# A change to a kernel

A Trainium2 kernel in Tile. Each change is traced through the code before it is run; then its result is given, and at the end why.

## The inputs

From the reference program:

~~~python
D_MODEL = 2048
BATCH = 1
SEQ = 256
DEPTH = 2
GRID_W = 64
CTX_LEN = 256
EPS = 1e-6
NA_HEADS = 16
NA_HEAD_DIM = 128
NA_WIDTH = NA_HEADS * NA_HEAD_DIM
NA_KH = 8
NA_KW = 16
SSD_HEAD_DIM = 64
SSD_WIDTH = D_MODEL
SSD_HEADS = SSD_WIDTH // SSD_HEAD_DIM
SSD_GROUPS = 8
SSD_HPG = SSD_HEADS // SSD_GROUPS
SSD_STATE = 128
SSD_CONV = 5
SSD_CHUNK = 128
SSD_XBC = SSD_WIDTH + 2 * SSD_GROUPS * SSD_STATE
SC_WIDTH = D_MODEL
SC_CONV = 3
MIX_WIDTH = NA_WIDTH + SSD_WIDTH
COL_Q = 0
COL_GATE_A = COL_Q + NA_WIDTH
COL_Z = COL_GATE_A + NA_WIDTH
COL_K = COL_Z + SSD_WIDTH
COL_V = COL_K + NA_WIDTH
COL_XBC = COL_V + NA_WIDTH
COL_DT = COL_XBC + SSD_XBC
EVEN_IN = COL_DT + 2 * SSD_HEADS
ODD_IN = 4 * SC_WIDTH
N_EVEN = (DEPTH + 1) // 2
N_ODD = DEPTH // 2
kernel_name = 'hybrid_natten_ssd_shortconv_dit'
_drawn_inputs = setup_inputs
def setup_inputs(seed: int = 0) -> dict:
    key = jax.random.key(seed)
    ks = jax.random.split(key, 21)
    nrm = jax.random.normal
    dt0 = jnp.exp(jax.random.uniform(ks[11], (N_EVEN, 2, SSD_HEADS), minval=float(np.log(1e-3)), maxval=float(np.log(1e-1))))
    return {
        'x': nrm(ks[0], (BATCH, SEQ, D_MODEL), jnp.float32),
        'c': nrm(ks[1], (BATCH, D_MODEL), jnp.float32),
        'ctx': nrm(ks[2], (BATCH, CTX_LEN, D_MODEL), jnp.float32),
        'c_ctx': nrm(ks[3], (D_MODEL,), jnp.float32),
        'ada_w': nrm(ks[4], (DEPTH, D_MODEL, 3 * D_MODEL), jnp.float32) * (0.5 * D_MODEL ** -0.5),
        'ada_b': nrm(ks[5], (DEPTH, 3 * D_MODEL), jnp.float32) * 0.02,
        'norm_g': 1.0 + 0.05 * nrm(ks[6], (DEPTH, D_MODEL), jnp.float32),
        'na_ssd_w_in': nrm(ks[7], (N_EVEN, D_MODEL, EVEN_IN), jnp.float32) * D_MODEL ** -0.5,
        'ssd_conv_w': nrm(ks[8], (N_EVEN, SSD_CONV, SSD_XBC), jnp.float32) * SSD_CONV ** -0.5,
        'ssd_conv_b': nrm(ks[9], (N_EVEN, SSD_XBC), jnp.float32) * 0.02,
        'ssd_a_log': jnp.log(jax.random.uniform(ks[10], (N_EVEN, 2, SSD_HEADS), minval=1.0, maxval=16.0)),
        'ssd_dt_bias': dt0 + jnp.log(-jnp.expm1(-dt0)),
        'ssd_d': 1.0 + 0.1 * nrm(ks[12], (N_EVEN, SSD_HEADS), jnp.float32),
        'ssd_norm_g': 1.0 + 0.05 * nrm(ks[13], (N_EVEN, SSD_WIDTH), jnp.float32),
        'q_norm_g': 1.0 + 0.05 * nrm(ks[14], (N_EVEN, NA_HEAD_DIM), jnp.float32),
        'k_norm_g': 1.0 + 0.05 * nrm(ks[15], (N_EVEN, NA_HEAD_DIM), jnp.float32),
        'na_rpb': nrm(ks[16], (N_EVEN, NA_HEADS, 2 * NA_KH - 1, 2 * NA_KW - 1), jnp.float32) * 0.1,
        'na_ssd_w_out': nrm(ks[17], (N_EVEN, MIX_WIDTH, D_MODEL), jnp.float32) * MIX_WIDTH ** -0.5,
        'sc_w_in': nrm(ks[18], (N_ODD, D_MODEL, ODD_IN), jnp.float32) * D_MODEL ** -0.5,
        'sc_conv_w': nrm(ks[19], (N_ODD, SC_CONV, SC_WIDTH), jnp.float32) * SC_CONV ** -0.5,
        'sc_w_out': nrm(ks[20], (N_ODD, SC_WIDTH, D_MODEL), jnp.float32) * SC_WIDTH ** -0.5,
    }
def setup_inputs(seed=0):
    import zlib
    import numpy as np
    out = dict(_drawn_inputs(seed))
    spreads = {}
    factors = {'ctx': 3.036,
     'ssd_conv_b': 8.0,
     'ssd_d': 7.602,
     'ssd_norm_g': 4.706,
     'q_norm_g': 8.0,
     'k_norm_g': 8.0,
     'na_rpb': 64.0}
    for name, (base, spread) in spreads.items():
        noise = np.random.default_rng([zlib.crc32(name.encode()), seed]).standard_normal(out[name].shape)
        drawn = base * np.exp(spread * noise) if base else spread * noise
        out[name] = jnp.asarray(drawn.astype(out[name].dtype))
    for name, factor in factors.items():
        out[name] = (out[name] * factor).astype(out[name].dtype)
    return out
~~~

## The kernel

This version passes the check below. Parts that the changes do not touch are left out, as marked.

~~~python
from collections import defaultdict, deque
from contextlib import ExitStack
import concourse.bass as bass
import concourse.tile as tile
from concourse import mybir
from concourse._compat import with_exitstack
F32 = mybir.dt.float32
F32R = mybir.dt.float32r
AF = mybir.ActivationFunctionType
ALU = mybir.AluOpType
AX = mybir.AxisListType
D = 2048
KB = 16
EPS = 1e-6
COL_Q, COL_G, COL_Z, COL_K, COL_V, COL_X = 0, 2048, 4096, 6144, 8192, 10240
COL_B, COL_C, COL_DT = 12288, 13312, 14336
_off = {}
_n = 0
for _name, _w in (("c", 16), ("cc", 16), ("g0", 16), ("ab0", 48), ("g1", 16), ("ab1", 48), ("cw", 160), ("cb", 32),
                  ("sg", 16), ("qg", 1), ("kg", 1), ("scw", 48), ("dtb", 1), ("alog", 1), ("dcol", 16)):
    _off[_name] = (_n, _n + _w)
    _n += _w
NSMALL, NFIRST = _n, 96
_coff = {}
_n = 0
for _name, _w in (("ident", 128), ("sel", 2), ("mhalf", 32), ("strip", 640), ("mask", 64)):
    _coff[_name] = (_n, _n + _w)
    _n += _w
NCONST, CFIRST = _n, 162
class Plan:
    NAMES = {"PE": "PE", "DVE": "DVE", "Activation": "ACT", "Pool": "POOL", "SP": "SP"}
    RATE = 270.0
    def __init__(self):
        self.t = dict.fromkeys(("PE", "DVE", "ACT", "POOL", "SP"), 0.0)
        self.w, self.r, self.last = defaultdict(float), defaultdict(float), defaultdict(float)
        self.dma = 0.0
        self.pool = (0.0, 0.0)
    def keys(self, ap):
        a, n = ap.ap, ap.tensor.name
        if type(ap.tensor).__name__ == "Tile" and not n.startswith("dram"):
            lo = ap.offset % a[0][0] if a[0][0] else ap.offset
            hi = lo + sum(abs(s) * (c - 1) for s, c in a[1:])
            return [(n, u) for u in range(lo // 128, hi // 128 + 1)]
        if n.startswith("in_") or n.startswith("out_"):
            return []
        hi = ap.offset + sum(abs(s) * (c - 1) for s, c in a)
        return [(n, u) for u in range(ap.offset // 256, hi // 256 + 1)]
    def ready(self, aps):
        return max((self.w[k] for a in aps for k in self.keys(a)), default=0.0)
    @staticmethod
    def size(a):
        n = 1
        for _, c in a.ap[1:]:
            n *= c
        return n
# ... lines 56 to 78 left out
    def psum(aps):
        return any(a.tensor.name.startswith("bank") for a in aps)
    def add(self, b):
        i = b.ins
        e, op = self.NAMES[str(i.engine).split(".")[-1]], i.opcode
        ins = [x.bass_ap for x in i.ins if hasattr(x, "bass_ap")]
        outs = [x.bass_ap for x in i.outs if hasattr(x, "bass_ap")]
        ki, ko = [k for a in ins for k in self.keys(a)], [k for a in outs for k in self.keys(a)]
        s = self.t[e]
        for k in ki:
            s = max(s, self.w[k] + 60)
        for k in ko:
            s = max(s, 0.0 if e == "PE" else self.w[k] + 60, self.r[k] + 60)
        if op == "DMACopy":
            n = 4
            for _, c in outs[0].ap:
                n *= c
            self.t[e] = s + 450
            if e == "SP":
                self.dma = max(self.dma, s + 1000) + n / self.RATE
                done = free = self.dma + 1000
            else:
                done = free = max(self.dma, s + 1000) + n / self.RATE + 2500
        else:
            d, lat = self.cost(e, op, i, ins, outs)
            if e == "DVE" and not self.psum(ins + outs) and self.pool[0] <= s < self.pool[1]:
                s = self.pool[1]
            if e == "POOL":
                self.pool = (s, s + d)
            self.t[e] = s + d
            free, done = s + d, s + d + lat
        for k in ki:
            self.r[k] = max(self.r[k], free)
            self.last[k[0]] = max(self.last[k[0]], free)
        for k in ko:
            self.w[k] = done
            self.last[k[0]] = max(self.last[k[0]], done)
        return b
class Task:
    def __init__(self, gen, tmps=0, halves=0):
        self.gen, self.tmps, self.halves, self.cond, self.on = gen, tmps, halves, None, False
@with_exitstack
def kernel_body(ctx: ExitStack, tc, x, cx, ada_w, ada_b, w_in, w_out, sc_in, sc_out, rpb, small, const,
                       strict, rows, out):
    nc = tc.nc
    PS = bass.MemoryType.PSUM
    sb = ctx.enter_context(tc.tile_pool(name="sb", bufs=1))
    pj = ctx.enter_context(tc.tile_pool(name="pj", bufs=1, space=PS))
    dr = ctx.enter_context(tc.tile_pool(name="dr", bufs=1, space=bass.MemoryType.DRAM))
    ctx.enter_context(tc.manual_schedule())
    V, S, G, T, DMA = nc.vector, nc.scalar, nc.gpsimd, nc.tensor, nc.sync
    DMA2 = nc.scalar
    plan = Plan()
    E = plan.add
    def st(shape, tag, dt=F32, name=None):
        return sb.tile(list(shape), dt, tag=tag, name=name or tag, bufs=1)
    def drt(shape, name):
        return dr.tile(list(shape), F32, name="dram_" + name)
    NTMP, NHALF, NRAW, NW = 10, 9, 5, 3
    free_t = [st([128, 512], f"tmp{k}") for k in range(NTMP)]
    free_h = [st([128, 256], f"half{k}") for k in range(NHALF)]
    free_b = [pj.tile([128, 512], F32, tag=f"bank{k}", name=f"bank{k}", bufs=1) for k in range(8)]
    free_r = [st([128, 1024], f"raw{k}") for k in range(NRAW)]
    WH = [st([128, 1024], f"wH{k}", F32R) for k in range(NW)]
    WL = [st([128, 1024], f"wL{k}", F32R) for k in range(NW)]
    KT, QT, Vt, gt = st([128, 4, 512], "KT", F32R), st([128, 4, 256], "QT", F32R), st([128, 4, 512], "Vt"), st([128, 4, 256], "gt")
    KL, QL = st([128, 4, 512], "KL", F32R), st([128, 4, 256], "QL", F32R)
    sz, xtm, yi = st([128, 4, 256], "sz"), st([128, 2, 512], "xtm"), st([128, 4, 256], "yi")
    PT = [st([128, 4, 256], f"PT{k}") for k in range(2)]
    spare = [t.rearrange("p a b -> p (a b)") for t in (PT[0], PT[1], xtm, yi)]
    free_r += spare
    spare_names = {t.tensor.name for t in spare}
    def take(pool):
        b = min(pool, key=lambda a: plan.last[a.tensor.name])
        pool[:] = [a for a in pool if a is not b]
        return b
    tmp, half, raw_ = (lambda: take(free_t)), (lambda: take(free_h)), (lambda: take(free_r))
    two = lambda ap: ap.rearrange("p (a b) -> p a b", a=2)
    four = lambda ap: ap.rearrange("p (a b) -> p a b", a=4)
    def mm(o, l, r, start, stop):
        E(T.matmul(o, l, r, start=start, stop=stop, skip_group_check=True))
    def turn(o, i):
        k = i.shape[0]
        E(T.transpose(o, i, ident if k == 128 else ident[:k, :k]))
    urgent, side, back = [], [], []
    got = set()
    HOR = ((urgent, 4500.0), (side, 2500.0), (back, 1500.0))
    budget = [NTMP, NHALF]
    reserve = [0]
    def spawn(q, gen, tmps=0, halves=0):
        q.append(Task(gen, tmps, halves))
    def cap(task, tmps, halves):
        budget[0] += task.tmps - tmps
        budget[1] += task.halves - halves
        task.tmps, task.halves = tmps, halves
    def begin(task):
        if task.on:
            return True
        if task.tmps > budget[0] or task.halves > budget[1]:
            return False
        budget[0] -= task.tmps
        budget[1] -= task.halves
        task.on = True
        run(None, task)
        return True
    def run(q, task):
        while True:
            try:
                task.cond = next(task.gen)
            except StopIteration:
                cap(task, 0, 0)
                task.cond = "end"
                return
            if task.cond[0] != "cap":
                return
            cap(task, *task.cond[1:])
    def grow(task):
        _, t, h = task.cond
        if t - task.tmps > budget[0] or h - task.halves > budget[1]:
            return False
        cap(task, t, h)
        return True
    def may(task, hor, isurg):
        eng, aps, nb = task.cond
# ... lines 203 to 225 left out
    def sweep(q):
        q[:] = [t for t in q if t.cond != "end"]
    hold = [False]
    halfsplit = []
    def pump():
        splits_try()
        again = True
        while again:
            again = False
            for q, hor in HOR[:2] if hold[0] else HOR:
# ... lines 236 to 247 left out
                if again:
                    break
    def force(ok, qs=(urgent, side)):
        pump()
        while not ok():
            best = None
            for q in qs:
                for task in list(q):
# ... lines 256 to 260 left out
                    eng, f, nb = task.cond
                    if eng in ("if", "grow"):
                        if not (f() if eng == "if" else f - task.tmps <= budget[0] and nb - task.halves <= budget[1]):
                            continue
                        when_ = 0.0
                    else:
                        if len(free_b) < nb:
                            continue
                        when_ = max(plan.t["ACT" if eng == "AQ" else eng], plan.ready(f))
                    if best is None or when_ < best[0]:
                        best = (when_, q, task)
            if best is None:
                raise RuntimeError("nothing to emit: " + str([(k, t.on, t.cond if t.cond is None else t.cond[0],
                                   t.gen.__name__) for k, q in enumerate((urgent, side, back)) for t in q]) + str(budget)
                                   + str(len(free_b)))
            if best[2].cond[0] == "grow":
                grow(best[2])
            run(best[1], best[2])
            sweep(best[1])
            pump()
    def banks(n):
        force(lambda: len(free_b) >= n)
        return [take(free_b) for _ in range(n)]
    def bank():
        return take(free_b)
    def give(pool, *bs):
        pool.extend(bs)
    W_ = lambda eng, *aps, nb=0: (eng, aps, nb)
    when = lambda f: ("if", f, 0)
    sm = st([128, NSMALL], "small")
    E(DMA.dma_start(sm[:, :NFIRST], small[:, :NFIRST]))
    cs_ = st([128, NCONST], "const")
    E(DMA.dma_start(cs_[:, :CFIRST], const[:, :CFIRST]))
    P_ = lambda n: sm[:, _off[n][0]:_off[n][1]]
    C_ = lambda n: cs_[:, _coff[n][0]:_coff[n][1]]
    ident, strip, mask, mhalf = C_("ident"), C_("strip"), C_("mask"), C_("mhalf")
    U, ONES, L = strip[:, 128:256], strip[:, 256:384], strip[:, 384:512]
    loads, wq = deque(), deque()
    pos = dict(load=0, split=0, use=0)
    RAW, HL = {}, {}
    onload = {}
    later = deque()
    started = [False]
    ngem = [0]
    def issue():
        while (loads or later) and (free_r or (loads and callable(loads[0]))):
            if loads and callable(loads[0]):
                loads.popleft()()
                continue
            if later and (not loads or (ngem[0] < loads[0][7] and len(RAW) - ngem[0] >= 5 - loads[0][7])):
                kind, key, w, r0, nb, c0, n = later.popleft()
                ngem[0] += 1
# ... lines 313 to 322 left out
    def weight(w, r0, nb, c0, n):
        loads.append(("w", nw[0], w, r0, nb, c0, n, room[0]))
        nw[0] += 1
    lows = deque()
    def split():
        k = pos["split"]
        raw, v = RAW.pop(k)
        nb, n = v.shape[1], v.shape[2]
        if n == 64:
            while lows:
                low_part()
            W = WH[k % NW].rearrange("p (b c) -> p b c", b=nb)
# ... lines 335 to 341 left out
        H = WH[k % NW][:, :nb * n].rearrange("p (b c) -> p b c", b=nb)
# ... lines 343 to 346 left out
    def low_part():
        k, H, Lo, v, raw = lows.popleft()
        E(V.tensor_tensor(out=Lo, in0=v, in1=H.bitcast(F32), op=ALU.subtract))
        HL[k] = (H, Lo)
        give_raw(raw)
        issue()
    def lows_try():
        while lows and not hold[0] and plan.ready([lows[0][1]]) <= max(plan.t["PE"], plan.t["DVE"]) + 200:
            low_part()
# ... lines 356 to 359 left out
        def rest():
            E(V.tensor_tensor(out=Lo[:, b], in0=v[:, b], in1=H[:, b].bitcast(F32), op=ALU.subtract))
            if b:
                RAW.pop(0)
                HL[0] = (H, Lo)
                pos["split"] += 1
                give_raw(raw)
                issue()
        halfsplit.append(rest)
    def splits_try():
        if hold[0]:
            return
        lows_try()
        while pos["split"] < pos["use"] + NW and pos["split"] in RAW:
            if plan.ready([RAW[pos["split"]][1]]) > max(plan.t["PE"], plan.t["ACT"]) + 300:
                return
            split()
            lows_try()
    def use(ahead=0):
        k = pos["use"] + ahead
        while pos["split"] <= k:
            while pos["split"] not in RAW:
                issue()
                if pos["split"] not in RAW:
                    force(lambda: pos["split"] in RAW, (urgent, side, back))
            split()
        while k not in HL:
            low_part()
        splits_try()
        return HL.pop(k)
    def used():
        pos["use"] += 1
        splits_try()
    def q_ada(j, *parts):
        for part, base in ((0, 2048), (1, 0)):
            if parts and part not in parts:
                continue
            for q in range(4):
                loads.append(("a", ("ada", j, part, q), ada_w[0], q * 512, 4, base + j * 256, 256, 2))
    def q_proj(w, c0, nc_, rows=D):
        room[0] = 2 if w is w_in and c0 >= COL_K else 1
        nb = 1024 // nc_
        for r0 in range(0, rows, nb * 128):
            weight(w, r0, nb, c0, nc_)
    def give_raw(raw):
        if not (spare_names and started[0] and raw.tensor.name in spare_names):
            free_r.append(raw)
    def later_loads():
        started[0] = True
        free_r[:] = [a for a in free_r if a.tensor.name not in spare_names]
        for n in range(16):
            lay = 0 if n < 4 else 1
            c0 = 4096 + n * 512 if n < 4 else (n - 4) * 512
            for k in range(8):
                later.append(("g", ("gem", n, k), ada_w[lay], k * 256, 2, c0, 512))
    CK, CV, CQ, CG = (lambda a: COL_K + a * 512), (lambda a: COL_V + a * 512), (lambda a: a * 512), (lambda a: COL_G + a * 512)
# ... lines 416 to 419 left out
    E(V.scalar_tensor_tensor(out=cth, in0=cth, scalar=1.0, in1=sm[:, 0:32], op0=ALU.add, op1=ALU.mult))
    csil = st([128, 32], "csil")
    E(V.tensor_scalar(out=csil, in0=cth, scalar1=0.5, scalar2=None, op0=ALU.mult))
    E(V.tensor_copy(cpad[:, :, 0], csil[:, 0:16]))
    E(V.tensor_copy(cpad[:, :, 1], csil[:, 16:32]))
    def w_seg(j, *cs):
        for c in cs:
            weight(w_in, j * 256, 2, c(0), 512)
# ... lines 428 to 456 left out
        for ip in order:
# ... lines 458 to 465 left out
    def rstd(o, s, n, eps, w):
        E(V.tensor_scalar(out=o, in0=s, scalar1=1.0 / n, scalar2=eps, op0=ALU.mult, op1=ALU.add))
        E(G.tensor_tensor(out=o, in0=o, in1=mhalf[:, :w], op=ALU.pow))
    XS = {}
    ssq = st([128, 16], "ssq")
    def x_load(t):
        src = x if t < 2 else cx
        r0 = (t % 2) * 128
        for q in range(4):
            xt = st([128, 512], f"hH{4 * t + q}", name=f"xs{4 * t + q}")
            E(DMA.dma_start(xt, src[r0:r0 + 128, q * 512:(q + 1) * 512]))
            XS[4 * t + q] = xt
# ... lines 478 to 481 left out
    E(V.tensor_scalar(out=bs1, in0=P_("ab0")[:, 16:32], scalar1=1.0, scalar2=None, op0=ALU.add))
# ... lines 483 to 497 left out
        E(V.tensor_reduce(out=rx[:, t:t + 1], in_=ssq[:, 4 * t:4 * t + 4], axis=AX.X, op=ALU.add))
# ... lines 499 to 520 left out
    def x_gen(c):
        ts = (2 * c, 2 * c + 1)
        for t in ts:
            yield from x_norm(t)
            if c:
                yield from x_pair(0, (t,))
        for k2 in range(c, KB // 2):
            yield from x_pair(k2, ts)
    hH, hL = [None] * KB, [None] * KB
    def mm_act(ps, actH, actL, H, Lo, first, last):
        for t in range(len(ps)):
            tt = slice(t * 128, (t + 1) * 128)
            o = ps[t][:, :H.shape[-1]]
            mm(o, actH[:, tt], H, first, False)
            mm(o, actH[:, tt], Lo, False, False)
            mm(o, actL[:, tt], H, False, last)
            pump()
    def mm_ws(ps, actH, actL, H, Lo, n, first, last):
        for b in range(H.shape[-1] // 128):
            bb = slice(b * 128, (b + 1) * 128)
            if n == 512:
                o, f = ps[b], first
            else:
                o, f = ps[b // 2][:, (b % 2) * 256:(b % 2) * 256 + 256], first and b % 2 == 0
            mm(o, H[:, bb], actH[:, :n], f, False)
            mm(o, H[:, bb], actL[:, :n], False, False)
            mm(o, Lo[:, bb], actH[:, :n], False, last)
            if n == 512 or b % 2:
                pump()
    def mm_both(ps, act, H, Lo, first, last):
        for b, o in enumerate(ps):
            bb = slice(b * 128, (b + 1) * 128)
            mm(o, H[:, bb], act, first, False)
            mm(o[:, :256], Lo[:, bb], act[:, :256], False, last)
            if b % 2:
                pump()
    def chunk(kb0, kind, ps, first, last, lhs=None):
        H, Lo = use()
        nb = H.shape[1]
# ... lines 560 to 570 left out
    free_rows = [0]
    def proj(nc_, kind, ps, nxt, leave=False):
        nb = 1024 // nc_
        for kb in range(0, KB, nb):
            if kb + 2 * nb >= KB:
                reserve[0] = nxt
            chunk(kb, kind, ps, kb == 0, kb + nb >= KB)
            if leave:
                free_rows[0] = kb + nb
        reserve[0] = 0
# ... lines 581 to 649 left out
    bias = [st([128, 3, 256], f"bias{k}") for k in range(2)]
# ... lines 651 to 654 left out
    def part_gen(j, key, t, o, p):
        yield when(lambda: j == 0 or ("part", j - 1, key, t) in got)
        yield W_("ACT" if j == 0 else "DVE", p)
        if j == 0:
            E(S.copy(o, p))
        else:
            E(V.tensor_tensor(out=o, in0=o, in1=p, op=ALU.add))
        give(free_b, p)
        got.add(("part", j, key, t))
# ... lines 664 to 718 left out
    def rows_(j, key, t, ps, HLo, first, last):
        for k in range(2):
            kb = 2 * j + k
            tt = slice(t * 128, (t + 1) * 128)
            mm(ps, hH[kb][:, tt], HLo[0][:, k], first and k == 0, False)
            mm(ps, hL[kb][:, tt], HLo[0][:, k], False, False)
            mm(ps, hH[kb][:, tt], HLo[1][:, k], False, last and k == 1)
            pump()
    pars = {"K": parK, "V": parV}
    def kv(j, key, t, HLo):
        ps, = banks(1)
        rows_(j, key, t, ps, HLo, True, True)
        spawn(urgent, part_gen(j, key, t, pars[key][t], ps))
    def b_part(j):
        H, Lo = use()
        for k in range(2):
            mm_ws(psB0, hH[2 * j + k], hL[2 * j + k], H[:, k], Lo[:, k], 512, j == 0 and k == 0, j == 7 and k == 1)
        used()
    for j in range(8):
# ... lines 738 to 761 left out
        else:
# ... lines 763 to 770 left out
            b_part(j)
    force(lambda: all(("part", 7, key, t) in got for key in "KV" for t in range(4)), (urgent,))
    got.add(("V", 0))
    cwh = st([128, 160], "cwh")
    E(V.tensor_scalar(out=cwh, in0=P_("cw"), scalar1=0.5, scalar2=None, op0=ALU.mult))
    cbh = st([128, 32], "cbh")
    E(V.tensor_scalar(out=cbh, in0=P_("cb"), scalar1=0.5, scalar2=None, op0=ALU.mult))
    scwh = st([128, 48], "scwh")
    E(V.tensor_scalar(out=scwh, in0=P_("scw"), scalar1=0.5, scalar2=None, op0=ALU.mult))
    gqk = st([128, 1], "gqk")
    E(V.scalar_tensor_tensor(out=gqk, in0=P_("qg"), scalar=float(128 ** -0.5), in1=P_("kg"), op0=ALU.mult, op1=ALU.mult))
    rpbs = drt([16, 64, 320], "rpbs")
    E(DMA.dma_start(rpbs, bass.AP(tensor=rpb.tensor, offset=76, ap=[[465, 16], [0, 64], [1, 320]])))
    dcol = P_("dcol")
    for b_ in bias:
        E(G.memset(b_[:, 2, :], 0.0))
    mixd = drt([32, 128, 256], "mixd")
    def put_mix(i, o):
        yield W_("AQ", o)
        E(DMA2.dma_start(mixd[i], o))
        give(free_h, o)
        written.add(i)
    written = set()
    attn = [0]
    def kq_gen(key, a, ps, nt, stat, dst, low, banked):
        for t in range(nt):
            yield W_("ACT", ps[t])
            jk = tmp()
            for h in range(4):
                E(S.activation(jk[:, h * 128:h * 128 + 128], ps[t][:, h * 128:h * 128 + 128], AF.Square,
                               accum_out=stat[:, 4 * t + h:4 * t + h + 1]))
            give(free_t, jk)
        yield W_("DVE", stat)
        rstd(stat[:, :4 * nt], stat[:, :4 * nt], 128, EPS, 4 * nt)
        kns = {}
        def norm(t):
            kn = kns[t] = tmp()
            E(V.tensor_tensor(out=four(kn), in0=ps[t].rearrange("p (h d) -> p h d", h=4),
                              in1=stat[:, 4 * t:4 * t + 4].unsqueeze(2).to_broadcast([128, 4, 128]), op=ALU.mult))
            if banked:
                give(free_b, ps[t])
        for t in range(nt):
            yield W_("DVE", stat)
            norm(t)
        yield when(lambda: not (attn[0] < 8 * (a if key else 0)))
        for t in range(nt):
            yield W_("PE", kns[t], nb=1)
            pt = bank()
            for h in range(4):
                turn(pt[:, h * 128:(h + 1) * 128], kns[t][:, h * 128:(h + 1) * 128])
            o = slice(t * 128, (t + 1) * 128)
            yield W_("ACT", pt)
            if key == "K":
                give(free_t, kns[t])
                E(S.copy(dst[:, :, o], four(pt)))
                yield W_("DVE", dst[:, :, o])
                E(V.tensor_tensor(out=low[:, :, o], in0=four(pt), in1=dst[:, :, o].bitcast(F32), op=ALU.subtract))
            else:
                E(S.mul(dst[:, :, o], four(pt), gqk))
                yield W_("DVE", dst[:, :, o])
                E(V.scalar_tensor_tensor(out=low[:, :, o], in0=four(pt), scalar=gqk, in1=dst[:, :, o].bitcast(F32),
                                         op0=ALU.mult, op1=ALU.subtract))
                give(free_t, kns[t])
            give(free_b, pt)
        got.add((key, a))
    def v_gen(a, ps):
        yield when(lambda: not (attn[0] < 8 * a))
        for t in range(4):
            yield W_("ACT", ps[t])
            E(S.copy(Vt[:, t, :], ps[t]))
            give(free_b, ps[t])
        got.add(("V", a))
    def silu2_gen(key, a, ps, dst, ok):
        yield when(lambda: ok())
        for b in range(2):
            yield W_("ACT", ps[b])
            th = tmp()
            E(S.activation(th, ps[b], AF.Tanh, scale=0.5))
            yield W_("DVE", th)
            E(V.scalar_tensor_tensor(out=dst[:, 2 * b:2 * b + 2, :].rearrange("p b c -> p (b c)"), in0=th, scalar=1.0,
                                     in1=ps[b], op0=ALU.add, op1=ALU.mult))
            give(free_t, th)
            give(free_b, ps[b])
        got.add((key, a))
    b0 = rpbs[0, :, :]
    s4s = [st([128, 8], f"s4_{k}") for k in range(4)]
    def head_gen(a, h):
        hd = 4 * a + h
        bt, s4, P = bias[hd % 2], s4s[hd % 4], PT[hd % 2]
        yield when(lambda: hd < 2 or ("pv", hd - 2) in got)
        yield W_("SP")
        for r in range(4):
            E(DMA.dma_start(bt[64 * (r % 2):64 * (r % 2) + 64, r // 2, :].rearrange("p (a b) -> p a b", a=4),
                            bass.AP(tensor=b0.tensor, offset=b0.offset + hd * 64 * 320 + (7 - r) * 31 - 61,
                                    ap=[[319, 64], [31, 4], [1, 64]])))
        yield W_("DVE", bt)
        bv = bt[:, 0:2, :].rearrange("p q (r c) -> p (q r) c", c=64)
        E(V.tensor_tensor(out=bv, in0=bv, in1=mask.unsqueeze(1).to_broadcast([128, 8, 64]), op=ALU.add))
        sps = {}
        def score(qt):
            ps = bank()
            o = slice(qt * 128, (qt + 1) * 128)
            mm(ps, QT[:, h, o], KT[:, h, :], True, False)
            mm(ps, QT[:, h, o], KL[:, h, :], False, False)
            mm(ps, QL[:, h, o], KT[:, h, :], False, True)
            return ps
        def top(qt, ps):
            sp = sps[qt] = tmp()
            E(V.tensor_tensor_reduce(out=two(sp), in0=two(ps), in1=bt[:, 1:3, :] if qt else bt[:, 0::2, :], scale=1.0,
                                     scalar=-3.0e38, op0=ALU.add, op1=ALU.max, accum_out=s4[:, qt:qt + 1]))
            give(free_b, ps)
            E(V.tensor_scalar(out=s4[:, 2 + qt:3 + qt], in0=s4[:, qt:qt + 1], scalar1=-1.0, scalar2=None, op0=ALU.mult))
            yield W_("ACT", sp, s4)
            E(S.activation(sp, sp, AF.Exp, bias=s4[:, 2 + qt:3 + qt], scale=1.0, accum_out=s4[:, 4 + qt:5 + qt]))
        def scale_(qt):
            sp = sps[qt]
            E(V.reciprocal(s4[:, 6 + qt:7 + qt], s4[:, 4 + qt:5 + qt]))
            E(V.tensor_scalar(out=sp, in0=sp, scalar1=s4[:, 6 + qt:7 + qt], scalar2=0.5, op0=ALU.mult, op1=ALU.mult))
        def trans(qt):
            pt = bank()
            for kt in range(4):
                turn(pt[:, kt * 128:(kt + 1) * 128], sps[qt][:, kt * 128:(kt + 1) * 128])
            give(free_t, sps[qt])
            return pt
        yield when(lambda: ("K", a) in got and ("Q", a) in got)
        yield ("grow", 2, 0)
        yield W_("PE", KL[:, h, :], QL[:, h, :], nb=1)
        p0 = score(0)
        yield W_("DVE", p0)
        yield from top(0, p0)
        yield W_("PE", nb=1)
        p1 = score(1)
        yield W_("DVE", p1)
        yield from top(1, p1)
        yield W_("DVE", sps[0])
        scale_(0)
        yield W_("DVE", sps[1])
        scale_(1)
        for qt in range(2):
            yield W_("PE", sps[qt], nb=1)
            pt = trans(qt)
            yield W_("ACT", pt)
            E(S.copy(P[:, :, qt * 128:(qt + 1) * 128], four(pt)))
            give(free_b, pt)
        yield ("cap", 0, 0)
        yield when(lambda: ("V", a) in got and ("G", a) in got)
        yield ("grow", 0, 1)
        yield W_("PE", P, Vt, nb=1)
        po = bank()
        for kt in range(4):
            mm(po[:, :256], Vt[:, kt, h * 128:(h + 1) * 128], P[:, kt, :], kt == 0, kt == 3)
        got.add(("pv", hd))
        yield W_("DVE", po)
        o = half()
        E(V.tensor_tensor(out=o, in0=po[:, :256], in1=gt[:, h, :], op=ALU.mult))
        give(free_b, po)
        attn[0] += 2
        yield from put_mix(hd, o)
    dtl, csl, wst, wl = st([128, 2, 64], "dtl"), st([128, 2, 64], "csl"), st([128, 2, 64], "wst"), st([128, 64], "wl")
    ncs, ebc = st([128, 2, 64], "ncs"), st([128, 64], "ebc")
    csr, exr = drt([64, 256], "csr"), drt([64, 256], "exr")
    def dt_gen(ps):
        f, b = slice(0, 32), slice(32, 64)
        per = lambda ap: ap.unsqueeze(1).to_broadcast([128, 4, 64])
        tt, rw = tmp(), half()
        E(DMA.dma_start(rw[:, :128], rows[0].partition_broadcast(128)))
        yield W_("ACT", ps)
        E(S.copy(tt, ps))
        give(free_b, ps)
        yield W_("PE", tt, nb=1)
        pt = bank()
# ... lines 942 to 946 left out
        e, s = tt[:, :256], tt[:, 256:]
        v4 = four(vm)
        p4 = four(pt)
        E(S.copy(v4, p4[:, :, 64:]))
        yield W_("DVE", vm)
        E(V.tensor_tensor(out=v4, in0=p4[:, :, :64], in1=v4, op=ALU.add))
        give(free_b, pt)
        E(V.tensor_tensor(out=v4, in0=v4, in1=per(rw[:, :64]), op=ALU.add))
# ... lines 955 to 957 left out
        E(S.activation(e, e, AF.Exp, scale=-1.0))
        yield W_("DVE", tt)
        E(V.tensor_scalar(out=s, in0=e, scalar1=2.0, scalar2=None, op0=ALU.add))
        E(V.reciprocal(s, s))
        yield W_("DVE", tt)
        E(V.tensor_tensor(out=s, in0=s, in1=e, op=ALU.mult))
        E(V.tensor_tensor(out=s2, in0=s, in1=s, op=ALU.mult))
        E(V.tensor_scalar(out=e, in0=s2, scalar1=1.0 / 17, scalar2=None, op0=ALU.mult))
# ... lines 966 to 969 left out
        E(V.scalar_tensor_tensor(out=e, in0=e, scalar=1.0, in1=s, op0=ALU.add, op1=ALU.mult))
        E(V.tensor_scalar(out=vf, in0=vf, scalar1=0.0, scalar2=None, op0=ALU.max))
        E(V.scalar_tensor_tensor(out=vf, in0=e, scalar=2.0, in1=vf, op0=ALU.mult, op1=ALU.add))
        E(V.scalar_tensor_tensor(out=four(s2m), in0=v4, scalar=-1.0, in1=per(rw[:, 64:128]), op0=ALU.mult, op1=ALU.mult))
# ... lines 974 to 994 left out
        E(V.tensor_scalar(out=ncs, in0=csl, scalar1=-1.0, scalar2=None, op0=ALU.mult))
# ... lines 996 to 999 left out
        E(V.tensor_tensor(out=wl[:, f], in0=wl[:, f], in1=dtm[:, 0, f], op=ALU.mult))
        E(V.tensor_tensor(out=wl[:, b], in0=wl[:, b], in1=dtm[:, 1, b], op=ALU.mult))
        E(V.tensor_tensor(out=wst, in0=wst, in1=dtm[:, 2:4, :], op=ALU.mult))
# ... lines 1003 to 1021 left out
        E(S.activation(acc_, p3, AF.Identity, bias=cbh[:, ch:ch + 1], scale=cwh[:, 64 + ch:64 + ch + 1]))
# ... lines 1023 to 1032 left out
    def conv_end(acc_, th, o):
        E(V.scalar_tensor_tensor(out=o, in0=th, scalar=1.0, in1=acc_, op0=ALU.add, op1=ALU.mult))
# ... lines 1035 to 1062 left out
    def make_c(s, ps):
        yield when(lambda: not (ssd_done[0] < 2 * s))
        for i in range(2):
            ac, th = half(), half()
            c3, t3 = ac.rearrange("p (s t) -> p s t", s=1), th.rearrange("p (s t) -> p s t", s=1)
            yield from conv(ps[:, i * 256:(i + 1) * 256], 24 + 2 * s + i, 1, c3, t3)
            conv_end(c3, t3, Cl[:, i:i + 1, :])
            give(free_h, ac, th)
        give(free_b, ps)
        got.add(("C", s))
# ... lines 1073 to 1154 left out
    def group_gen(s, gi):
# ... lines 1156 to 1162 left out
        CB = tmp()
# ... lines 1164 to 1210 left out
        py = bank()
# ... lines 1212 to 1232 left out
        E(V.tensor_tensor(out=sqs[0], in0=sqs[0], in1=sqs[1], op=ALU.add))
# ... lines 1234 to 1243 left out
        E(V.tensor_scalar(out=r2, in0=pst[:, 0:2], scalar1=1.0 / 256, scalar2=4 * EPS, op0=ALU.mult, op1=ALU.add))
        give(free_b, pst)
        E(G.tensor_tensor(out=r2, in0=r2, in1=mhalf[:, :2], op=ALU.pow))
# ... lines 1247 to 1268 left out
    def do_g(a, nxt):
        psG = banks(2)
        proj(512, 256, psG, nxt)
        spawn(urgent, silu2_gen("G", a, psG, gt, lambda: attn[0] >= 8 * a and (a or ("K", 0) in got)), 1)
    def do_ssd(s, nxt):
        if s:
            psB = banks(2)
            proj(256, 512, psB, 1)
            spawn(urgent, make_b(s, psB), 3)
        psC, = banks(1)
        proj(256, 256, [psC], 4)
        spawn(urgent, make_c(s, psC), 0, 2)
        psX = banks(4)
        proj(512, 512, psX, 2)
        for gi in range(2):
            spawn(urgent, make_x(s, gi, psX[2 * gi:2 * gi + 2]), 3)
        psZ = banks(2)
        proj(512, 256, psZ, nxt)
        spawn(urgent, silu2_gen("Z", s, psZ, sz, lambda: ssd_done[0] >= 2 * s and ("K", 0) in got), 1)
        for gi in range(2):
            spawn(side, group_gen(s, gi), 4, 4)
# ... lines 1290 to 1294 left out
    for k in range(2):
        W, _ = use()
        for kb in range(8 * k, 8 * k + 8):
            mm(psD, W[:, kb - 8 * k], hH[kb], kb == 0, False)
            mm(psD, W[:, kb - 8 * k], hL[kb], False, kb == KB - 1)
            pump()
        used()
    spawn(urgent, dt_gen(psD), 1, 3)
    do_ssd(0, 2)
    def do_qk(a, nxt):
        psQ = banks(2)
        proj(512, "act", psQ, 4)
        spawn(urgent, kq_gen("Q", a, psQ, 2, statq, QT, QL, True), 2)
        psK = banks(4)
        proj(512, "act", psK, nxt)
        spawn(urgent, kq_gen("K", a, psK, 4, statk, KT, KL, True), 4)
        for h in range(4):
            spawn(side, head_gen(a, h))
    def do_gv(a, nxt):
        do_g(a, 4)
        psV = banks(4)
        proj(512, "act", psV, nxt, a == 3)
        spawn(urgent, v_gen(a, psV))
    for a in range(1, 3):
        do_qk(a, 2)
        do_gv(a, 2)
        do_ssd(a, 2)
    do_qk(3, 2)
    do_ssd(3, 2)
    mH = [None] * 32
    def mix_gen(ip):
        yield when(lambda: 2 * ip in written and 2 * ip + 1 in written and free_rows[0] > (2 * ip + 1) % 16)
        yield W_("AQ", mixd[2 * ip:2 * ip + 2])
        mx = tmp()
        m3 = two(mx)
        E(DMA2.dma_start(m3, mixd[2 * ip:2 * ip + 2].rearrange("b p c -> p b c")))
        yield W_("ACT", mx)
        for j in range(2):
            i = 2 * ip + j
            hl = st([128, 2, 256], f"hH{i}" if i < 16 else f"hL{i - 16}", F32R, name=f"mix{i}")
            E(S.copy(hl[:, 0], m3[:, j]))
            E(V.tensor_tensor(out=hl[:, 1], in0=m3[:, j], in1=hl[:, 0].bitcast(F32), op=ALU.subtract))
            mH[i] = hl
        give(free_t, mx)
    def mixes(k):
        for ip in order[k::3]:
            yield from mix_gen(ip)
    for k in range(3):
        spawn(urgent, mixes(k), 1)
    do_gv(3, 4)
    done = []
# ... lines 1346 to 1348 left out
    at = [0]
    def res_gen(k, c0, ps):
        cols = slice(c0, c0 + 512)
        yield when(lambda: n_back[0] >= 3)
        yield W_("SP", mrow[0:1])
        g2 = []
        for t in range(2):
            yield when(lambda: at[0] >= 9 + 3 * t or k in passed)
            gb, xr = tmp(), tmp()
            E(DMA.dma_start(gb, mrow[0, cols].partition_broadcast(128)))
            E(DMA.dma_start(xr, x[t * 128:(t + 1) * 128, cols]))
            g2.append((gb, xr))
        for t in range(2):
            gb, xr = g2[t]
            yield when(lambda: x1 and (k in passed or ("rows", k, t) in got))
            yield W_("DVE", ps[t], gb)
            E(V.tensor_tensor(out=gb, in0=ps[t], in1=gb, op=ALU.mult))
# ... lines 1366 to 1368 left out
            if t:
                got.add(("x1", k))
            yield W_("ACT", x1[t][:, cols])
            E(S.activation(xr, x1[t][:, cols], AF.Square, accum_out=ss1[:, t, k:k + 1]))
            give(free_t, gb, xr)
            got.add(("sq", k, t))
        done.append(k)
    A1 = st([128, KB], "A1")
    S1 = M1[:, 0]
    r1 = st([128, 2], "r1")
    h1 = {}
    rb1 = []
    late = [PT[0][:, k, :] for k in range(4)] + [PT[1][:, k, :] for k in range(4)] + \
        [xtm[:, k // 2, (k % 2) * 256:(k % 2) * 256 + 256] for k in range(4)] + [yi[:, k, :] for k in range(4)]
    held = {}
    def turn_gen():
        yield when(lambda: n_back[0] >= 11.5 and attn[0] == 32 and ssd_done[0] == 8)
        E(V.scalar_tensor_tensor(out=A1, in0=M1[:, 1], scalar=1.0, in1=P_("g1"), op0=ALU.add, op1=ALU.mult))
        for kp in range(0, KB, 2):
            yield when(lambda: ("x1", kp // 4) in got and (kp < 8 or len(passed) == 4))
            yield W_("PE", x1[0][:, kp * 128:(kp + 2) * 128], x1[1][:, kp * 128:(kp + 2) * 128], nb=1)
            pt = bank()
            for b in range(2):
                for t in range(2):
                    turn(pt[:, b * 256 + t * 128:b * 256 + (t + 1) * 128], x1[t][:, (kp + b) * 128:(kp + b + 1) * 128])
            if kp == 14:
                keep_up(8)
                yield when(lambda: ("sq", 3, 1) in got)
            for b in range(2):
                kb = kp + b
                if kp < 8 or kp == 14:
                    yield W_("ACT", pt)
                    E(S.activation(late[kb], pt[:, b * 256:(b + 1) * 256], AF.Copy, scale=A1[:, kb:kb + 1]))
                else:
                    held[kb] = pt
                got.add(("turn", kb))
            if kp < 8 or kp == 14:
                give(free_b, pt)
    def keep_up(n):
        pt = bank()
        for _ in range(n):
            turn(pt[:, :128], ident)
        give(free_b, pt)
    s3 = st([128, 2], "s3")
    def norm_gen():
        yield when(lambda: all(("sq", k, 1) in got for k in range(3)))
        yield W_("DVE", ss1)
        E(V.tensor_reduce(out=s3, in_=ss1[:, :, 0:3], axis=AX.X, op=ALU.add))
        E(V.tensor_scalar(out=s3, in0=s3, scalar1=D * EPS, scalar2=None, op0=ALU.add))
        dg = half()
        rb = None
        for t in range(2):
            dt_ = dg[:, t * 128:(t + 1) * 128]
            yield when(lambda: ("sq", 3, t) in got)
            yield W_("DVE", ss1[:, t])
            r = r1[:, t:t + 1]
# ... lines 1425 to 1441 left out
        def low(kb):
            E(V.scalar_tensor_tensor(out=hls[kb][:, 1], in0=late[kb], scalar=S1[:, kb:kb + 1], in1=hls[kb][:, 0].bitcast(F32),
                                     op0=ALU.add, op1=ALU.subtract))
            hL[kb] = hls[kb][:, 1]
            h1[kb] = hls[kb].rearrange("p a b -> p (a b)")
# ... lines 1447 to 1472 left out
    NTAIL = 13
# ... lines 1474 to 1476 left out
        for ip in range(16):
# ... lines 1478 to 1527 left out
    def ordered(k, gen):
        yield when(lambda: seq[0] == k)
        yield from gen
        seq[0] += 1
    def both(p, o=None):
        yield W_("ACT", p)
        o = half() if o is None else o
        E(S.copy(o, p[:, 256:]))
        yield W_("DVE", o)
        E(V.tensor_tensor(out=o, in0=p[:, :256], in1=o, op=ALU.add))
        give(free_b, p)
        return o
    def cg_gen(i, ps):
        for b in range(4):
            yield from both(ps[b], cg[:, b, :])
# ... lines 1543 to 1557 left out
    def bg_gen(i, ps):
        for b in range(4):
            bg = yield from both(ps[b])
            yield W_("DVE", bg, v[:, b, :])
            E(V.tensor_tensor(out=v[:, b, :], in0=bg, in1=v[:, b, :], op=ALU.mult))
            give(free_h, bg)
# ... lines 1564 to 1587 left out
    def fin_gen(n, ps):
# ... lines 1589 to 1593 left out
        for t in range(2):
# ... lines 1595 to 1601 left out
            E(DMA.dma_start(out[t * 128:(t + 1) * 128, cols], o))
            give(free_t, o)
        give(free_t, gb)
    for n in range(4):
        if n == 1:
            force(lambda: n_back[0] >= 15, (urgent, back))
        ps = banks(2)
        for kb in range(0, KB, 2):
            force(lambda: y2[kb + 1] is not None)
            chunk(kb, "act", ps, kb == 0, kb == KB - 2, lambda i: (y2[i][:, 0], y2[i][:, 1]))
        spawn(urgent, fin_gen(n, ps), 3)
    force(lambda: not urgent, (urgent,))
_INS = ['x', 'cx', 'ada_w', 'ada_b', 'w_in', 'w_out', 'sc_in', 'sc_out', 'rpb', 'small', 'const', 'strict', 'rows']
def kernel(**inputs):
    import numpy as np
    import concourse.bacc as bacc
    from concourse.bass_utils import run_bass_kernel_spmd
    f = lambda n: np.asarray(inputs[n])
    chan = lambda v: np.asarray(v).reshape(-1, 128).T
    def col(v):
        o = np.zeros((128, 1), np.float32)
        o[:v.size, 0] = v.ravel()
        return o
    small = np.concatenate([
        chan(f('c')), chan(f('c_ctx')), chan(f('norm_g')[0]), chan(f('ada_b')[0]), chan(f('norm_g')[1]), chan(f('ada_b')[1]),
        chan(f('ssd_conv_w')[0]), chan(f('ssd_conv_b')[0]), chan(f('ssd_norm_g')[0]), col(f('q_norm_g')), col(f('k_norm_g')),
        chan(f('sc_conv_w')[0]), col(f('ssd_dt_bias')), col(f('ssd_a_log')),
        chan(np.repeat(f('ssd_d')[0], 64))], axis=1)
    j = np.arange(128)
    qc, kc = j % 64, np.arange(64)
    start = np.clip(qc - 8, 0, 48)
    ok = (kc[None] >= start[:, None]) & (kc[None] < start[:, None] + 16)
    one = lambda m: m.astype(np.float32)
    le, lt = one(j[:, None] <= j[None]), one(j[:, None] < j[None])
    z, o = np.zeros((128, 128), np.float32), np.ones((128, 128), np.float32)
    const = np.concatenate([
        np.eye(128, dtype=np.float32), one((j[:, None] % 32) == np.arange(2)[None]), np.full((128, 32), -0.5, np.float32),
        z, le, o, le.T, z, np.where(ok, 0, -1e30).astype(np.float32)], axis=1)
    strict = np.stack([lt.T, lt], axis=1)
    arr = {
        'x': f('x')[0], 'cx': f('ctx')[0], 'ada_w': f('ada_w'), 'ada_b': f('ada_b'), 'w_in': f('na_ssd_w_in')[0],
        'w_out': f('na_ssd_w_out')[0], 'sc_in': f('sc_w_in')[0], 'sc_out': f('sc_w_out')[0], 'rpb': f('na_rpb')[0],
        'small': small, 'const': const, 'strict': strict,
        'rows': np.concatenate([f('ssd_dt_bias')[0].reshape(1, 64), f('ssd_a_log')[0].reshape(1, 64)], axis=1)}
    nc = bacc.Bacc("TRN2", target_bir_lowering=False, num_devices=1, dynamic_dma_scratch_size=1024)
    arrays, args = {}, []
    for n in _INS:
        a = np.ascontiguousarray(arr[n])
        arrays[f"in_{n}"] = a
        args.append(nc.dram_tensor(f"in_{n}", a.shape, mybir.dt.from_np(a.dtype), kind="ExternalInput").ap())
    args.append(nc.dram_tensor("out_0", (256, D), F32, kind="ExternalOutput").ap())
# ... lines 1653 to 1657 left out
~~~

## The check

Each version is built for the chip and then run in the instruction-level simulator with its race detector on. The run must end, and the outputs must be finite and agree with the reference within bounds. A version can fail by a data race, a semaphore race, a deadlock, NaN or inf, wrong values, a read of memory that it has not written, or a refusal by the build. The simulator fills memory that was never written with NaN and refuses most reads of bytes that still belong to an earlier tile. Tile gives a tile its slot at its first write; tiles of one tag take their slots in the order in which the code first writes them, while other ready work may be reordered; a deadlock over slots is found when the kernel is built. The race detector takes semaphore waits and drains, with what follows from them, as order. Queue order serves between TensorE's matmuls and transposes, except in the row-tile case below; on another engine it does not order a compute instruction's write after an earlier compute instruction's read, whatever the distance. It also counts as data races, when nothing orders them, two engines on one PSUM bank and 32-partition quadrant, reads included; two matmuls from different row tiles of one tiling mode into one bank and quadrant; and two Pool instructions in which different Q7 cores both read or both write the same 16 partitions, the cores being counted from each operand's start partition. A wait on an engine's compute instruction covers its earlier compute instructions. Most reads of SBUF or PSUM bytes last written under another tensor's name are refused, padding included.

## Change 1, to the kernel above

~~~diff
--- before.py
+++ after.py
@@ -785,7 +785,17 @@
     for b_ in bias:
         E(G.memset(b_[:, 2, :], 0.0))
     mixd = drt([32, 128, 256], "mixd")
+    mH = [None] * 32
     def put_mix(i, o):
+        if free_rows[0] > i % 16:
+            yield W_("ACT", o)
+            hl = st([128, 2, 256], f"hH{i}" if i < 16 else f"hL{i - 16}", F32R, name=f"mix{i}")
+            E(S.copy(hl[:, 0], o))
+            yield W_("DVE", hl[:, 0])
+            E(V.tensor_tensor(out=hl[:, 1], in0=o, in1=hl[:, 0].bitcast(F32), op=ALU.subtract))
+            mH[i] = hl
+            give(free_h, o)
+            return
         yield W_("AQ", o)
         E(DMA2.dma_start(mixd[i], o))
         give(free_h, o)
@@ -856,7 +866,8 @@
     s4s = [st([128, 8], f"s4_{k}") for k in range(4)]
     def head_gen(a, h):
         hd = 4 * a + h
-        bt, s4, P = bias[hd % 2], s4s[hd % 4], PT[hd % 2]
+        bt, s4 = bias[hd % 2], s4s[hd % 4]
+        PH, PL = (st([128, 4, 256], f"PT{k}", F32R, name=f"P{'HL'[k]}{hd}") for k in range(2))
         yield when(lambda: hd < 2 or ("pv", hd - 2) in got)
         yield W_("SP")
         for r in range(4):
@@ -906,19 +917,35 @@
         scale_(0)
         yield W_("DVE", sps[1])
         scale_(1)
+        yield when(lambda: hd < 1 or ("pv", hd - 1) in got)
         for qt in range(2):
+            o = slice(qt * 128, (qt + 1) * 128)
             yield W_("PE", sps[qt], nb=1)
             pt = trans(qt)
             yield W_("ACT", pt)
-            E(S.copy(P[:, :, qt * 128:(qt + 1) * 128], four(pt)))
+            E(S.copy(PH[:, :, o], four(pt)))
+            yield W_("DVE", PH[:, :, o])
+            E(V.tensor_tensor(out=PL[:, :, o], in0=four(pt), in1=PH[:, :, o].bitcast(F32), op=ALU.subtract))
             give(free_b, pt)
         yield ("cap", 0, 0)
         yield when(lambda: ("V", a) in got and ("G", a) in got)
-        yield ("grow", 0, 1)
-        yield W_("PE", P, Vt, nb=1)
+        yield ("grow", 2, 1)
+        yield W_("ACT", Vt)
+        vs = [tmp(), tmp()]
+        VH, VL = (four(v) for v in vs)
+        vh = Vt[:, :, h * 128:(h + 1) * 128]
+        E(S.copy(VH.bitcast(F32R), vh))
+        yield W_("DVE", vs[0])
+        E(V.tensor_tensor(out=VL.bitcast(F32R), in0=vh, in1=VH, op=ALU.subtract))
+        yield W_("PE", PL, vs[1], nb=1)
         po = bank()
+        VH, VL = VH.bitcast(F32R), VL.bitcast(F32R)
         for kt in range(4):
-            mm(po[:, :256], Vt[:, kt, h * 128:(h + 1) * 128], P[:, kt, :], kt == 0, kt == 3)
+            mm(po[:, :256], VH[:, kt], PH[:, kt, :], kt == 0, False)
+            mm(po[:, :256], VH[:, kt], PL[:, kt, :], False, False)
+            mm(po[:, :256], VL[:, kt], PH[:, kt, :], False, kt == 3)
+        give(free_t, *vs)
+        yield ("cap", 0, 1)
         got.add(("pv", hd))
         yield W_("DVE", po)
         o = half()
@@ -1321,16 +1348,19 @@
         do_ssd(a, 2)
     do_qk(3, 2)
     do_ssd(3, 2)
-    mH = [None] * 32
     def mix_gen(ip):
-        yield when(lambda: 2 * ip in written and 2 * ip + 1 in written and free_rows[0] > (2 * ip + 1) % 16)
-        yield W_("AQ", mixd[2 * ip:2 * ip + 2])
+        pair = (2 * ip, 2 * ip + 1)
+        yield when(lambda: all(i in written or mH[i] is not None for i in pair) and free_rows[0] > (2 * ip + 1) % 16)
+        pair = [i for i in pair if mH[i] is None]
+        if not pair:
+            return
+        i0, n = pair[0], len(pair)
+        yield W_("AQ", mixd[i0:i0 + n])
         mx = tmp()
         m3 = two(mx)
-        E(DMA2.dma_start(m3, mixd[2 * ip:2 * ip + 2].rearrange("b p c -> p b c")))
+        E(DMA2.dma_start(m3[:, :n], mixd[i0:i0 + n].rearrange("b p c -> p b c")))
         yield W_("ACT", mx)
-        for j in range(2):
-            i = 2 * ip + j
+        for j, i in enumerate(pair):
             hl = st([128, 2, 256], f"hH{i}" if i < 16 else f"hL{i - 16}", F32R, name=f"mix{i}")
             E(S.copy(hl[:, 0], m3[:, j]))
             E(V.tensor_tensor(out=hl[:, 1], in0=m3[:, j], in1=hl[:, 0].bitcast(F32), op=ALU.subtract))
~~~

### Trace

1. The diff, hunk by hunk.
- Hunk 1 moves `mH` up and gives `put_mix` a direct path. It writes a new tile `mix{i}` on tag `hH{i}` or `hL{i-16}` when `free_rows[0] > i % 16`.
- Hunk 2 drops `P = PT[hd % 2]`. Each head now creates PH on tag `PT0` (name `PH{hd}`) and PL on tag `PT1` (name `PL{hd}`), both `[128, 4, 256]` F32R.
- Hunk 3 adds a wait on `("pv", hd - 1)`, copies and subtracts into PH and PL, takes two tmps for VH and VL, and issues three matmuls per kt into one bank. The budget grows by 2 tmps and 1 half, and is later cut to 0 and 1.
- Hunk 4 lets `mix_gen` skip members already in `mH` and load one or two members.

2. `put_mix` direct path. `free_rows[0]` is 0 until the last V projection, `proj(512, "act", psV, nxt, a == 3)`, sets it to kb + nb after each chunk. At kb = 0 with nb = 2 it becomes 2, so indices with i % 16 < 2 pass. At the end it is 16. Could hH[kb] still have a reader? The chunk's matmuls are emitted before `free_rows` is set, and the old `mix_gen` used the same bound on the same tags. The new tile's first write therefore comes after every emitted reader of the old holder, and Tile supplies the wait. Both halves of `hl` are written before `mH[i] = hl`. This place is closed by `free_rows[0] = kb + nb`.

3. Double creation of a mix tile. Could `mix_gen` and `put_mix` both write mix{i}? `put_mix` either sets `mH[i]` or adds i to `written`. `mix_gen` waits for one of the two and then filters on `mH[i] is None`. If `put_mix` is suspended between the copy and the subtract, `mH[i]` is still None and i is not in `written`, so `mix_gen` stays blocked. With a single member, n = 1, `m3[:, :1]` is `[128, 1, 256]`, and the source `mixd[i0:i0+1]` rearranges to p, 1, 256. The shapes match. If the single member is the odd one, i0 = 2·ip + 1 and j = 0 pick it correctly.

4. Engine legality in the head. VH is a F32 tmp of `[128, 4, 128]`. ScalarE writes it through an F32R bitcast and VectorE writes VL the same way. `po[:, :256]` takes 12 matmuls: start only at kt = 0 on the first, stop at kt = 3 on the last. The bank is not shared, so the bits stay set through the group. Stationary `VH[:, kt]` is 128×128 and moving `PH[:, kt, :]` is 128×256, so the output fits one bank. PSUM is read by ACT first and then by DVE. The DVE subtract reads PH, so it follows the ACT copy by data dependence.

5. Budget. At ("cap", 0, 0) the head gives back its two tmps and then grows by 2 tmps and 1 half. Two `group_gen` tasks at 4 tmps each leave 2 of 10. The head holds nothing while it waits, so it holds up no other task. `give(free_t, *vs)` returns both before ("cap", 0, 1). The counts agree.

6. PH slots between heads. PH0 and PH1 share `PT0` with bufs=1. Head 1 writes PH1 only after `("pv", 0) in got`, and that is added after head 0's last matmul is emitted. PH0 has no later accessor, so its release needs only those matmuls. The same holds for head 7 after head 6 and for head 15 after head 14. No cycle arises among the heads.

7. Who else holds tags `PT0` and `PT1`? The setup line stays: `PT = [st([128, 4, 256], f"PT{k}") for k in range(2)]`. Those two tiles join the raw buffers through `spare = [... (PT[0], PT[1], xtm, yi)]` and `free_r += spare`. There are 5 raw buffers plus 4 spares. `take` picks the least `plan.last`, and a tie at 0.0 resolves in list order, so raw0 to raw4 go first, then PT[0], then PT[1]. `issue` loops `while (loads or later) and (free_r ...)`, so with a full load queue it drains all nine. Its middle and the initial load list are left out. The printed loop condition nevertheless makes early DMA writes into PT[0] and PT[1] the natural result, before head 0. The old tiles then own the slots.

8. Are the old tiles used again after the heads? `late = [PT[0][:, k, :] for k in range(4)] + [PT[1][:, k, :] for k in range(4)] + ...` is unchanged by the diff. `turn_gen` writes `E(S.activation(late[kb], pt[...], AF.Copy, scale=A1[:, kb:kb + 1]))` for kb 0 to 7, into PT[0] for kb 0–3 and PT[1] for kb 4–7. `low(kb)` reads `in0=late[kb]`. These are accesses to the original tile objects, not to a fresh tile on the tag.

9. The order by hand:
- PT[0] is first written by a weight DMA and takes the only slot of tag `PT0`.
- Head 0 issues `S.copy(PH[:, :, o], four(pt))`. PH0 needs that slot, so it must wait for PT[0]'s release.
- PT[0]'s release follows all its accessors, among them the ACT instruction that writes late[0].
- That activation is gated by `attn[0] == 32`, so it is emitted after all 16 heads. It stands behind head 0's copy in the same ACT stream under `manual_schedule`.

Head 0's copy waits for the release, the release waits for late[0], and late[0] waits behind the copy. The cycle is closed. PT[1] and PL0 form the same cycle through DVE and ACT.

10. Could this end otherwise? In the old code the heads wrote PT[hd % 2] itself, so one tile lived through all three uses and no slot changed hands. If PT[0] had never been written early, PH0 would take the slot first, PH15 would be released after its matmuls, and PT[0] would receive the slot at late[0]. Step 7 makes that unlikely for PT[0], given nine buffers and a greedy loop. xtm and yi keep single tiles and are unaffected.

11. Weighing. Steps 2 to 6 found no fault. Steps 7 to 9 give a slot cycle that holds on every schedule once PT[0] serves as a raw buffer, and the build meets it before any value is computed. A refusal of stale bytes in `late` would come only if slots were handed over without waiting for the later accessors, which ranks second. The forecast is a deadlock over the slots of `PT0` and `PT1`, found at build.

Verdict before the run: it deadlocks (chance of passing: 4 in 100).

### Result

The version deadlocked.

~~~text
DeadlockException: Deadlock detected!
Tile PH0_1963 (needed by I-2325, InstTensorCopy from kernel.py::926) is waiting for a slot of tag 'PT0' of pool 'sb' (bufs=1); all of that tag's slots are held by PT0_112.
If the tiles on a line above must be live at the same time, raise bufs= for their tag or give some of them another tag.
  line 1683, in kernel: with tile.TileContext(nc) as tc:
~~~

## Trying a fix

Step 9 found this cycle: `PH0_1963` is its PH0, I-2325 the head's copy, `PT0_112` the original `PT[0]`, holding the one slot of `bufs=1`. The heads must write the original tiles; bitcast views do so for both tags, and leave `late` unchanged.

~~~diff
--- before.py
+++ after.py
@@ -868,5 +868,5 @@
         hd = 4 * a + h
         bt, s4 = bias[hd % 2], s4s[hd % 4]
-        PH, PL = (st([128, 4, 256], f"PT{k}", F32R, name=f"P{'HL'[k]}{hd}") for k in range(2))
+        PH, PL = (p.bitcast(F32R) for p in PT)
         yield when(lambda: hd < 2 or ("pv", hd - 2) in got)
         yield W_("SP")
~~~

Heads and `late` now use the same two tiles, so neither slot changes hands and no release is awaited. Space is unchanged, and the wait on `("pv", hd - 1)` keeps writes behind the previous head's matmuls. The shared names alter the plan's timing, so the emission order may shift and meet the temporary budget. The F32R views and direct mix tiles have yet to be run. A pass is likely. Chance of passing: 77 in 100.

The patched version was refused by the build.

~~~text
DOES NOT COMPILE: [INTERNAL_ERROR] [NCC_INLA001] Unhandled exception with message: === BIR verification failed ===
Reason: Instruction output is consumed by FP32r matmult I-2365 but is not rounded to FP32r
Instruction: I-149
Opcode: DMACopy
Instruction Source: (DMACopy: I-149)Source Kernel "kernel:"File "kernel.py",line 319
Output index: 0
Argument AP:
Access Pattern: [[1024,128],[256,4],[1,256]]
Offset: 0
Memory Location: {PT0_112}@SB<0,125056>(128x4096)#Internal DebugInfo: <PT0_112||[128, 4, 256]>
[cut]
~~~

### A second try, on top of the first

The slot deadlock is gone; the first patch fell short in storage type. The build refuses FP32r matmul I-2365 because I-149, a `DMACopy` from line 319, writes `PT0_112` unrounded; the backtrace is cut. The views made the raw buffer `PT[0]` an operand, although the heads overwrite it first. VH and VL share the slip: they view temporaries which DMAs and F32 instructions also fill. A repair needs tiles written only as F32R, without more SBUF. `PT0` can hold both parts of P for 128 queries, and `PT1` both parts of V: 2·4·128·4 = 4096 bytes each, the old tile size. Each query tile is then copied and multiplied in turn. `late` gets new tiles on those tags too; if it kept the original ones, the deadlock would return.

~~~diff
--- before.py
+++ after.py
@@ -868,5 +868,5 @@
         hd = 4 * a + h
         bt, s4 = bias[hd % 2], s4s[hd % 4]
-        PH, PL = (p.bitcast(F32R) for p in PT)
+        PP, VV = (st([128, 2, 4, 128], f"PT{k}", F32R, name=f"{'PV'[k]}s{hd}") for k in range(2))
         yield when(lambda: hd < 2 or ("pv", hd - 2) in got)
         yield W_("SP")
@@ -904,5 +904,5 @@
             give(free_t, sps[qt])
             return pt
-        yield when(lambda: ("K", a) in got and ("Q", a) in got)
+        yield when(lambda: all((n, a) in got for n in "KQVG"))
         yield ("grow", 2, 0)
         yield W_("PE", KL[:, h, :], QL[:, h, :], nb=1)
@@ -919,37 +919,32 @@
         scale_(1)
         yield when(lambda: hd < 1 or ("pv", hd - 1) in got)
+        yield ("grow", 2, 1)
+        yield W_("ACT", Vt)
+        vh = Vt[:, :, h * 128:(h + 1) * 128]
+        E(S.copy(VV[:, 0], vh))
+        yield W_("DVE", VV[:, 0])
+        E(V.tensor_tensor(out=VV[:, 1], in0=vh, in1=VV[:, 0].bitcast(F32), op=ALU.subtract))
+        o = half()
         for qt in range(2):
-            o = slice(qt * 128, (qt + 1) * 128)
+            q = slice(qt * 128, (qt + 1) * 128)
             yield W_("PE", sps[qt], nb=1)
             pt = trans(qt)
             yield W_("ACT", pt)
-            E(S.copy(PH[:, :, o], four(pt)))
-            yield W_("DVE", PH[:, :, o])
-            E(V.tensor_tensor(out=PL[:, :, o], in0=four(pt), in1=PH[:, :, o].bitcast(F32), op=ALU.subtract))
+            E(S.copy(PP[:, 0], four(pt)))
+            yield W_("DVE", PP[:, 0])
+            E(V.tensor_tensor(out=PP[:, 1], in0=four(pt), in1=PP[:, 0].bitcast(F32), op=ALU.subtract))
             give(free_b, pt)
-        yield ("cap", 0, 0)
-        yield when(lambda: ("V", a) in got and ("G", a) in got)
-        yield ("grow", 2, 1)
-        yield W_("ACT", Vt)
-        vs = [tmp(), tmp()]
-        VH, VL = (four(v) for v in vs)
-        vh = Vt[:, :, h * 128:(h + 1) * 128]
-        E(S.copy(VH.bitcast(F32R), vh))
-        yield W_("DVE", vs[0])
-        E(V.tensor_tensor(out=VL.bitcast(F32R), in0=vh, in1=VH, op=ALU.subtract))
-        yield W_("PE", PL, vs[1], nb=1)
-        po = bank()
-        VH, VL = VH.bitcast(F32R), VL.bitcast(F32R)
-        for kt in range(4):
-            mm(po[:, :256], VH[:, kt], PH[:, kt, :], kt == 0, False)
-            mm(po[:, :256], VH[:, kt], PL[:, kt, :], False, False)
-            mm(po[:, :256], VL[:, kt], PH[:, kt, :], False, kt == 3)
-        give(free_t, *vs)
+            yield W_("PE", PP, VV, nb=1)
+            po = bank()
+            for kt in range(4):
+                mm(po[:, :128], VV[:, 0, kt], PP[:, 0, kt], kt == 0, False)
+                mm(po[:, :128], VV[:, 0, kt], PP[:, 1, kt], False, False)
+                mm(po[:, :128], VV[:, 1, kt], PP[:, 0, kt], False, kt == 3)
+            if qt:
+                got.add(("pv", hd))
+            yield W_("DVE", po)
+            E(V.tensor_tensor(out=o[:, q], in0=po[:, :128], in1=gt[:, h, q], op=ALU.mult))
+            give(free_b, po)
         yield ("cap", 0, 1)
-        got.add(("pv", hd))
-        yield W_("DVE", po)
-        o = half()
-        E(V.tensor_tensor(out=o, in0=po[:, :256], in1=gt[:, h, :], op=ALU.mult))
-        give(free_b, po)
         attn[0] += 2
         yield from put_mix(hd, o)
@@ -1409,4 +1404,5 @@
     h1 = {}
     rb1 = []
+    PT[:] = [st([128, 4, 256], f"PT{k}", name=f"late{k}") for k in range(2)]
     late = [PT[0][:, k, :] for k in range(4)] + [PT[1][:, k, :] for k in range(4)] + \
         [xtm[:, k // 2, (k % 2) * 256:(k % 2) * 256 + 256] for k in range(4)] + [yi[:, k, :] for k in range(4)]
~~~

Every new matmul operand is written only as F32R. Each tag passes from the raw buffer through sixteen heads to `late`, and `attn[0] == 32` puts the last handover behind the heads. Waiting for V and G before taking temporaries avoids longer holding, and no head holds two banks in its product loop. Left-out uses of the old `PT` tiles, the changed emission order and the direct mix path remain risks. A pass is more likely than not. Chance of passing: 66 in 100.

The patched version passed the check.

The patch cures the slot cycle and the unrounded operands for the check (not run on a chip). It gives up an overlap, as scores now wait for V and G, and it makes each 256-column product two of 128. The moved wait, and the VH and VL slip that no message named, were not tested alone. The second try's "without more SBUF" is no shown need: no run reported SBUF full. The first try's "The heads must write the original tiles" was too strong: the patch that passed gives both the heads and `late` new tiles.

## Why change 1 failed

Tile hands out a slot at a tile's first write and frees it only after every access of its holder; the check's text gives the first half, and the deadlock message shows the slot still held by `PT0_112`. Before the change each `PT` tile served as load buffer, P and late storage, so no slot changed hands. After it, PH0 waits for `PT[0]`, whose `late` writes are emitted only at `attn[0] == 32`, behind all the heads.

The operand that the second message names came from the first try, by its F32R views of `PT`; in change 1 itself only VH and VL view F32 tiles in this way, and no message names them. The rule is in the build's refusal, here of a `DMACopy`: its output, consumed by an FP32r matmul, must be rounded to FP32r. An earlier load into that tile, which the heads overwrite first, counted too. The old heads multiplied P and `Vt` as F32.

On a chip. The build stops while the instructions are being ordered, so no program exists and nothing reaches a chip.

The trace in hindsight. The forecast was right. Steps 7 to 9 decided it. Recounted: 5 raw plus 4 spares is nine; kb 0–3 and 4–7 map to `PT[0]` and `PT[1]`; 16 heads × 2 = 32; 12 matmuls into `po` per head in change 1; 1024 // 512 = 2. Step 7 rested on the left-out body of `issue`; the first message settles who held the slot of `PT0`. Step 9's second cycle, PT[1] with PL0, is named by no message and was not run alone.

Step 4 looked at which engine writes the F32R bitcasts, not at the other writers of the temporaries that VH and VL view; no message names these two. In step 5, "The head holds nothing while it waits" is true of the wait on V and G, but the step passes over the wait on `("pv", hd - 1)`, where the head holds its two tmps of scores. No run failed by it. The patched version keeps the direct `put_mix` path and the single-member `mix_gen` load; it passed with them, but no run tested either alone.

To carry over. When a change makes new tiles on a tag whose slots older tiles may all hold, list every later access of the older tiles, aliases such as `late` and buffer pools included; if each slot's holder has one that must follow the new tile's first write, by its engine's order or by data, the slot cycle is closed. Before viewing an old F32 tile as F32R for a matmul instead, list its other writers too: an unrounded one can be refused.
